# A change to a kernel

A Trainium2 kernel in Tile for eight cores. Each change is traced through the code before it is run; then its result is given, and at the end why.

## The inputs

From the reference program:

~~~python
D_MODEL = 2048
BATCH = 1
SEQ = 256
DEPTH = 2
CHUNK = 64
N_EVEN = (DEPTH + 1) // 2
N_ODD = DEPTH // 2
POOL_WIDTH = D_MODEL // 2
POOL_WINDOWS = (2, 4, 8, 16)
POOL_GROUP = POOL_WIDTH // len(POOL_WINDOWS)
GLA_HEADS = 4
GLA_DV = (D_MODEL // 2) // GLA_HEADS
GLA_DK = GLA_DV // 2
GLA_GATE_RANK = 16
GLA_TAU = 16.0
OFF_Q = POOL_WIDTH
OFF_K = OFF_Q + GLA_HEADS * GLA_DK
OFF_V = OFF_K + GLA_HEADS * GLA_DK
OFF_R = OFF_V + GLA_HEADS * GLA_DV
OFF_LR = OFF_R + GLA_HEADS * GLA_DV
P_AB = OFF_LR + GLA_GATE_RANK
MIX_AB = POOL_WIDTH + GLA_HEADS * GLA_DV
ATT_HEADS = 16
ATT_HEAD_DIM = D_MODEL // ATT_HEADS
ATT_PAST_CHUNKS = 8
REL_CLIP = 256
FFN_DIM = 5504
CONV_WIDTH = 3
ALPHA = (2.0 * DEPTH) ** 0.25
BETA = (8.0 * DEPTH) ** -0.25
LN_EPS = 1e-5
kernel_name = "hybrid_pool_gla_chunkattn_deepnorm_adaln"
_drawn_inputs = setup_float32
def setup_float32(seed: int = 0) -> dict:
    key = jax.random.key(0)
    ks = jax.random.split(key, 20)
    D = D_MODEL
    def nrm(k, shape, scale):
        return jax.random.normal(k, shape, jnp.float32) * scale
    return {
        "x": nrm(ks[0], (BATCH, SEQ, D), 1.0),
        "c": nrm(ks[1], (BATCH, D), 1.0),
        "w_ada": nrm(ks[2], (DEPTH, D, 6 * D), 0.2 * D ** -0.5),
        "b_ada": nrm(ks[3], (DEPTH, 6 * D), 0.01),
        "ln_g": 1.0 + nrm(ks[4], (DEPTH, 2, D), 0.02),
        "ln_b": nrm(ks[5], (DEPTH, 2, D), 0.02),
        "w_in_ab": nrm(ks[6], (N_EVEN, D, P_AB), D ** -0.5),
        "w_gate_lr": nrm(ks[7], (N_EVEN, GLA_GATE_RANK, GLA_HEADS * GLA_DK), GLA_GATE_RANK ** -0.5),
        "b_gate": nrm(ks[8], (N_EVEN, GLA_HEADS * GLA_DK), 0.1),
        "gla_norm_g": 1.0 + nrm(ks[9], (N_EVEN, GLA_HEADS * GLA_DV), 0.02),
        "w_pool": nrm(ks[10], (N_EVEN, len(POOL_WINDOWS), POOL_GROUP, POOL_GROUP), POOL_GROUP ** -0.5),
        "pool_scale": 1.0 + nrm(ks[11], (N_EVEN, POOL_WIDTH), 0.02),
        "w_out_ab": nrm(ks[12], (N_EVEN, MIX_AB, D), BETA * MIX_AB ** -0.5),
        "w_qkv": nrm(ks[13], (N_ODD, D, 3 * D), D ** -0.5),
        "rel_bias": nrm(ks[14], (N_ODD, ATT_HEADS, 2 * REL_CLIP + 1), 0.5),
        "w_o": nrm(ks[15], (N_ODD, D, D), BETA * D ** -0.5),
        "w_up": nrm(ks[16], (DEPTH, D, 2 * FFN_DIM), D ** -0.5),
        "conv_w": nrm(ks[17], (DEPTH, CONV_WIDTH, FFN_DIM), CONV_WIDTH ** -0.5),
        "conv_b": nrm(ks[18], (DEPTH, FFN_DIM), 0.02),
        "w_down": nrm(ks[19], (DEPTH, FFN_DIM, D), BETA * FFN_DIM ** -0.5),
    }
def setup_float32(seed=0):
    import zlib
    import numpy as np
    out = dict(_drawn_inputs(seed))
    spreads = {}
    factors = {'b_ada': 5.477,
     'w_gate_lr': 3.425,
     'b_gate': 8.0,
     'gla_norm_g': 8.0,
     'pool_scale': 8.0,
     'conv_b': 8.0}
    for name, (base, spread) in spreads.items():
        noise = np.random.default_rng([zlib.crc32(name.encode()), seed]).standard_normal(out[name].shape)
        drawn = base * np.exp(spread * noise) if base else spread * noise
        out[name] = __import__('jax').numpy.asarray(drawn.astype(out[name].dtype))
    for name, factor in factors.items():
        out[name] = (out[name] * factor).astype(out[name].dtype)
    return out
def setup_inputs():
    return {k: jnp.asarray(v).astype(jnp.bfloat16) for k, v in setup_float32(0).items()}
~~~

## The kernel

This version passes the check below. Parts that the changes do not touch are left out, as marked.

~~~python
import numpy as np
import ml_dtypes
from concourse import mybir
import concourse.bass as bass
F32 = mybir.dt.float32
BF = mybir.dt.bfloat16
I32 = mybir.dt.int32
AF = mybir.ActivationFunctionType
OP = mybir.AluOpType
AX = mybir.AxisListType
ET = mybir.EngineType
CORES = ("core_a", "core_b", "hbm")
GROUPS = [list(range(8))]
ALPHA = 4.0 ** 0.25
EPS = 1e-5
NT = 16
T = 128
OWN = 16
WINDOWS = (2, 4, 8, 16)
def input_shard_spec():
    return {
        "c": (None, CORES),
        "w_ada": (None, CORES, None),
        "w_down": (None, CORES, None),
        "conv_w": (None, None, CORES),
        "conv_b": (None, CORES),
        "w_o": (None, CORES, None),
        "rel_bias": (None, CORES, None),
    }
def _tables():
# ... lines 31 to 38 left out
    for w in WINDOWS:
# ... lines 40 to 43 left out
        m = m - (s_src == s_dst) * cnt[None, :]
        pools.append(np.concatenate([m[:128, :128], m[:128, 128:], m[128:, 128:]], axis=1))
        cnts.append((1.0 / cnt)[None, :])
    return base.astype(ml_dtypes.bfloat16), np.stack(pools).astype(ml_dtypes.bfloat16), np.stack(cnts).astype(np.float32)
def kernel(tc, ins, outs):
# ... lines 49 to 52 left out
    cnt_d = nc.inline_tensor(cnt_np, name="tbl_cnt")
    pid = nc.partition_id()
    out = outs[0]
    from contextlib import ExitStack
    with ExitStack() as es:
        W = es.enter_context(tc.sbuf_pool(name="wts", bufs=1))
        WA = es.enter_context(tc.sbuf_pool(name="wada", bufs=6))
        C = es.enter_context(tc.sbuf_pool(name="consts", bufs=1))
        A = es.enter_context(tc.sbuf_pool(name="acts", bufs=2))
        PM = es.enter_context(tc.psum_pool(name="pmm", bufs=3))
        PA = es.enter_context(tc.psum_pool(name="paux", bufs=2))
        PL = es.enter_context(tc.psum_pool(name="pln", bufs=2))
        PD = es.enter_context(tc.psum_pool(name="pada", bufs=1))
        base = C.tile([128, 384], BF, name="base")
        pmat = C.tile([128, 384], BF, name="pmat")
        icnt = C.tile([128, 256], F32, name="icnt")
        ccol = C.tile([128, 2], BF, name="ccol")
        early = W.tile([128, 3, 4096], BF, name="early", tag="wd")
        xnat = early[:, 0, :].rearrange("p (g d) -> p g d", g=2)
        xT = early[:, 1, :].rearrange("p (t k) -> p t k", t=16)
        u0 = early[:, 2, :].rearrange("p (t k) -> p t k", t=16)
        vst = [C.tile([128, 128], BF, name="vst%d" % i) for i in range(5)]
        wg = C.tile([16, 128], BF, name="wg")
        wpool = C.tile([128, 2, 128], BF, name="wpool")
        bT = C.tile([128, 2, 2, 128], BF, name="bT")
        ident = base[:, 0:128]
        anti = base[:, 128:256]
        gmask = base[:, 256:384]
        yr_ = [C.tile([128, 8, 256], BF, name="yr%d" % g) for g in range(2)]
        ug_ = [C.tile([128, 8, 256], BF, name="ug%d" % g) for g in range(2)]
        ae_ = [C.tile([128, 8, n], F32, name="ae%d" % i) for i, n in enumerate((48, 48))]
        cc = es.enter_context(tc.collective(replica_groups=GROUPS, shared_outs=[x_[:] for x_ in yr_ + ug_ + ae_], sems=21))
        es.enter_context(tc.manual_schedule(engines={ET.PE, ET.DVE, ET.Activation, ET.Pool, ET.SP}))
        nsem = [0]
        def xchg(dst, src, **kw):
            sem = cc.sems[nsem[0]]
            nsem[0] += 1
            inc = cc.remote_dma_broadcast_einops(dst, src, remote_sem=sem, **kw)
            cc.wait_inc(sem, inc, acquire=[dst])
        q2 = nc.scalar
        q2.dma_start(out=ccol[:], in_=ins["c"].rearrange("o (p k) -> p (o k)", k=2))
        q2.dma_start(out=base[:], in_=base_d[:, :])
        q2.dma_start(out=vst[1][0:96, :], in_=ins["b_ada"][0].rearrange("(r f) -> r f", f=128))
        q2.dma_start(out=vst[4][0:1, :], in_=ins["gla_norm_g"][0:1, bass.ds(pid * 128, 128)])
        q2.dma_start(out=vst[4][1:2, :], in_=ins["pool_scale"][0:1, bass.ds(pid * 128, 128)])
        q2.dma_start(out=vst[4][2:3, :], in_=ins["b_gate"][0:1, bass.ds((pid // 2) * 128, 128)])
        q1 = nc.sync
        small = [
            lambda: q1.dma_start(out=wg[:], in_=ins["w_gate_lr"][0][:, bass.ds((pid // 2) * 128, 128)]),
            lambda: q1.dma_start(out=pmat[:], in_=pool_d[:, :, :].rearrange("w a b -> (w a) b")[bass.ds((pid // 2) * 128, 128), :]),
            lambda: q1.dma_start(out=icnt[:], in_=cnt_d[:, :, :].rearrange("w o s -> (w o) s")[bass.ds(pid // 2, 1), :].broadcast_to([128, 256])),
            lambda: q1.dma_start(out=wpool[:], in_=ins["w_pool"][0].rearrange("g (k c) d -> c (g k) d", c=128)[:, bass.ds((pid // 2) * 2, 2), bass.ds((pid % 2) * 128, 128)]),
        ]
        def late_loads():
            q = nc.gpsimd
            q.dma_start(out=vst[0][0:64, :], in_=ins["ln_g"].rearrange("l i (t f) -> (l i t) f", f=128))
            q.dma_start(out=vst[0][64:128, :], in_=ins["ln_b"].rearrange("l i (t f) -> (l i t) f", f=128))
            q.dma_start(out=vst[2][0:96, :], in_=ins["b_ada"][1].rearrange("(r f) -> r f", f=128))
            q.dma_start(out=vst[3][0:24, 0:112], in_=ins["conv_w"][:, :, 0:448].rearrange("l i (r f) -> (l i) r f", f=112))
            q.dma_start(out=vst[3][24:36, 0:120], in_=ins["conv_w"][:, :, 448:688].rearrange("l i (r f) -> (l i) r f", f=120))
            q.dma_start(out=vst[3][36:44, 0:112], in_=ins["conv_b"][:, 0:448].rearrange("l (r f) -> l r f", f=112))
            q.dma_start(out=vst[3][44:48, 0:120], in_=ins["conv_b"][:, 448:688].rearrange("l (r f) -> l r f", f=120))
            for h in range(2):
                for k in range(2):
                    a = ins["rel_bias"][0, h, 129 + 128 * k:129 + 128 * k + 128]
                    ap = bass.AP(tensor=a.tensor, offset=a.offset, ap=[[1, 128], [1, 128]])
                    q.dma_start(out=bT[:, h, k, :], in_=ap)
        hist = []
        def wload(out_, in_, us):
            i = nc.sync.dma_start(out=out_, in_=in_)
            tot = us
            for j in range(len(hist) - 1, -1, -1):
                tot += hist[j][1]
                if tot > 3.8:
                    tc.add_manual_dep(i.ins, hist[j][0].ins.name, mybir.DependencyInfo(mybir.DependencyClass.Sync, mybir.DependencyReason.DATA), reason="pace")
                    break
            hist.append((i, us))
        wq = nc.sync
        wada = ins["w_ada"]
        w_in = ins["w_in_ab"][0].rearrange("(k p) n -> p k n", p=128)
        wi = W.tile([128, 16, 912], BF, name="wi", tag="mixa")
        wo_ = W.tile([128, 2, 2048], BF, name="wo_", tag="mixb")
        def load_win():
            p2 = pid // 2
            cols = [
                (896, None, 16),
                (768, p2 * 128 + 1536, 128),
                (640, p2 * 128 + 1024, 128),
                (512, pid * 128 + 3072, 128),
                (0, p2 * 256 + 2048, 256),
                (256, p2 * 256, 256),
            ]
            for dst, off, n in cols:
                for k0 in ((0, 8) if n > 16 else (0,)):
                    kn = 8 if n > 16 else 16
                    s = w_in[:, k0:k0 + kn, bass.ds(off, n)] if off is not None else w_in[:, k0:k0 + kn, 4096:4112]
                    wload(wi[:, k0:k0 + kn, dst:dst + n], s, 1.5 if n > 16 else 0.9)
                    if small:
                        small.pop(0)()
        def load_wout():
            w = ins["w_out_ab"][0]
            wload(wo_[:, 0, :], w[bass.ds(pid * 128, 128), :], 1.6)
            wload(wo_[:, 1, :], w[bass.ds(pid * 128 + 1024, 128), :], 1.6)
        JC = ((0, 336), (336, 352))
        JT = ((0, 112), (112, 112), (224, 112), (336, 112), (448, 120), (568, 120))
        def load_up(l):
            wu = ins["w_up"][l].rearrange("(k p) n -> p k n", p=128)
            ts = []
            for ci, (c0, cn) in enumerate(JC):
                g_ = W.tile([128, 16, cn], BF, name="wug%d%d" % (l, ci), tag="wug%d" % ci)
                a_ = W.tile([128, 16, cn], BF, name="wua%d%d" % (l, ci), tag="wua%d" % ci)
                for t_, off in ((g_, 5504 + c0), (a_, c0)):
                    for k0 in (0, 4, 8, 12):
                        wload(t_[:, k0:k0 + 4, :], wu[:, k0:k0 + 4, bass.ds(pid * 688 + off, cn)], 1.05)
                ts.append((g_, a_))
            return ts
        def load_down(l):
            wd = W.tile([128, 6, 2048], BF, name="wd%d" % l, tag="wd")
            w = ins["w_down"][l]
            for q in range(4):
                cs = slice(q * 512, (q + 1) * 512)
                wload(wd[0:112, 0:4, cs], w[0:448, cs].rearrange("(j p) f -> p j f", p=112), 1.45)
                wload(wd[0:120, 4:6, cs], w[448:688, cs].rearrange("(j p) f -> p j f", p=120), 0.8)
            return wd
        wqk = W.tile([128, 16, 768], BF, name="wqk", tag="mixa")
        wo2 = W.tile([128, 2, 2048], BF, name="wo2", tag="mixb")
        def load_qkv():
            w = ins["w_qkv"][0].rearrange("(k p) n -> p k n", p=128)
            for i in (1, 0, 2):
                for k0 in (0, 8):
                    wload(wqk[:, k0:k0 + 8, i * 256:(i + 1) * 256], w[:, k0:k0 + 8, bass.ds(pid * 256 + i * 2048, 256)], 1.6)
            for k in range(2):
                wload(wo2[:, k, :], ins["w_o"][0][k * 128:(k + 1) * 128, :], 1.6)
        ones = C.tile([128, 128], F32, name="ones")
        nc.vector.memset(ones[:], 1.0 / 2048.0)
        one1 = C.tile([128, 1], F32, name="one1")
        nc.vector.memset(one1[:], 1.0)
        epst = C.tile([128, 1], F32, name="epst")
        nc.vector.memset(epst[:], EPS)
        cmask = C.tile([128, 256], F32, name="cmask")
# ... lines 193 to 195 left out
        ce = C.tile([128, 2], F32, name="ce")
        nc.scalar.activation(ce[:], ccol[:], AF.Tanh, scale=0.5)
        nc.vector.tensor_scalar(ce[:], ce[:], 0.5, 0.5, op0=OP.mult, op1=OP.add)
        cond = C.tile([128, 2], BF, name="cond")
        nc.vector.tensor_tensor(cond[:], ccol[:], ce[:], OP.mult)
        modT = [C.tile([128, 96], F32, name="mod%d" % l) for l in range(2)]
        vT = [C.tile([128, 128], F32, name="vT%d" % i) for i in range(5)]
        vA_ = C.tile([128, 128], F32, name="vTalpha")
        pd_all = PD.tile([128, 448], F32, name="adaps", tag="ada")
        ada_ps = pd_all[:, 0:192].rearrange("p (l c) -> p l c", l=2)
        ada_w = {}
        def warm(n):
            for _ in range(n):
                nc.tensor.matmul(pd_all[:, 192:448], ident, base[:, 0:256], start=True, stop=True)
        def vec_t(i, rows, cols=128):
            ps = PA.tile([128, 128], BF, name="vtp", tag="aux")
            nc.tensor.transpose(ps[0:cols, 0:rows], vst[i][0:rows, 0:cols], ident[0:rows, 0:rows])
            nc.vector.tensor_copy(vT[i][0:cols, 0:rows], ps[0:cols, 0:rows])
        def ada_load(l, v, hs=(0, 1)):
            for h in hs:
                t = WA.tile([128, 2, 1024], BF, name="wa")
                c0 = v * 2048 + h * 1024
                wload(t[:], wada[l].rearrange("(p k) f -> p k f", k=2)[:, :, c0:c0 + 1024], 1.6)
                ada_w[(l, v, h)] = t
        def ada_mm(l, v, hs=(0, 1)):
            for h in hs:
                wt = ada_w.pop((l, v, h))
                for t in range(8):
                    c = v * 16 + h * 8 + t
                    for k in range(2):
                        nc.tensor.matmul(ada_ps[:, l, c:c + 1], wt[:, k, t * 128:(t + 1) * 128], cond[:, k:k + 1], start=(k == 0), stop=(k == 1))
        ngath = [0]
        def ada_gather(*parts):
            i = ngath[0]
            ngath[0] += 1
            every = ae_[i % 2]
            n = sum(v1 - v0 for _, v0, v1 in parts) * 16
            mine = A.tile([128, n], F32, name="am%d" % i, tag="am", bufs=1)
            o = 0
            for l, v0, v1 in parts:
                w = (v1 - v0) * 16
                nc.vector.tensor_copy(mine[:, o:o + w], ada_ps[:, l, v0 * 16:v1 * 16])
                o += w
            xchg(every[:, :, 0:n], mine[:], repeat="R p f -> S p R f")
            def finish():
                o = 0
                for l, v0, v1 in parts:
                    w = (v1 - v0) * 16
                    m = modT[l][:, v0 * 16:v1 * 16]
                    nc.vector.tensor_reduce(m, every[:, :, o:o + w].rearrange("p r c -> p c r"), axis=AX.X, op=OP.add)
                    nc.vector.tensor_tensor(m, m, vT[1 + l][:, v0 * 16:v1 * 16], OP.add)
                    o += w
            return finish
        def mod(l, v):
            return modT[l][:, v * 16:(v + 1) * 16]
        def lng(l, i, tab=None):
            tab = vT[0] if tab is None else tab
            return tab[:, (l * 2 + i) * 16:(l * 2 + i + 1) * 16]
        def lnb(l, i, tab=None):
            tab = vT[0] if tab is None else tab
            return tab[:, 64 + (l * 2 + i) * 16:64 + (l * 2 + i + 1) * 16]
        def cvw(l, i, j, m):
            if i < 3:
                r = (l * 3 + i) * 4 + j if j < 4 else 24 + (l * 3 + i) * 2 + j - 4
            else:
                r = 36 + l * 4 + j if j < 4 else 44 + l * 2 + j - 4
            return vT[3][0:m, r:r + 1]
        gng = C.tile([128, 1], F32, name="gng")[:]
# ... lines 264 to 266 left out
        def make_coef(l, i):
            if (l, i) == (1, 1):
                return
            ml, s_, c_ = (l, 3, 4) if i == 0 else (l + 1, 0, 1)
            sp = C.tile([128, 16], F32, name="sp%d%d" % (l, i))
            nc.vector.tensor_scalar(sp[:], mod(ml, c_), 1.0, None, op0=OP.add)
            ca = C.tile([128, 16], F32, name="ca%d%d" % (l, i))
            cb = C.tile([128, 16], F32, name="cb%d%d" % (l, i))
            nc.vector.tensor_tensor(ca[:], lng(l, i), sp[:], OP.mult)
            nc.vector.tensor_tensor(cb[:], lnb(l, i), sp[:], OP.mult)
            nc.vector.tensor_tensor(cb[:], cb[:], mod(ml, s_), OP.add)
            coef[(l, i)] = (ca, cb)
        gates = {}
        def make_gate(l, i):
            gp = C.tile([128, 16], F32, name="gp%d%d" % (l, i))
            nc.vector.tensor_scalar(gp[:], mod(l, 2 if i == 0 else 5), 1.0, None, op0=OP.add)
            gates[(l, i)] = gp
        def bc(ap):
            return ap.unsqueeze(2).broadcast_to([128, 16, OWN])
        def bck(ap):
            return ap.unsqueeze(1).broadcast_to([128, 16, OWN])
        def quad(lhs, rhs_list, yp, tq):
            ps = PM.tile([128, 4, 128], F32, name="pj", tag="mm")
            for i in range(4):
                t = tq * 4 + i
                for k, r in enumerate(rhs_list):
                    nc.tensor.matmul(ps[:, i, :], lhs(k, t), r, start=(k == 0), stop=(k == len(rhs_list) - 1))
            o = yp[:, :, tq * 4:tq * 4 + 4, :].rearrange("p s t k -> p t s k")
            i_ = ps[:].rearrange("p t (s k) -> p t s k", s=8)
            if tq % 2 == 0:
                nc.vector.tensor_copy(o, i_)
            else:
                nc.scalar.copy(o, i_)
        def new_yp():
            return A.tile([128, 8, 16, OWN], BF, name="yp", tag="yp")
        def send(g, yp):
            xchg(yr_[g][:], yp[:].rearrange("p s t k -> p s (t k)"), rearrange="R p S f -> S p R f")
        def project(lhs, rhs_list, g):
            yp = new_yp()
            for tq in range(4):
                quad(lhs, rhs_list, yp, tq)
            send(g, yp)
        xres = [None, None]
        u_of = [None, None]
        def rsqrt(y, rs, tn, between=None):
            nc.vector.tensor_scalar(y.bitcast(I32), rs.bitcast(I32), -0.5, 1597466888.0, op0=OP.mult, op1=OP.add)
            for it, c in enumerate((1.5008789, 1.5000006)):
                nc.vector.tensor_tensor(tn, y, y, OP.mult)
                if it == 0 and between is not None:
                    between()
                nc.vector.scalar_tensor_tensor(tn, tn, -0.5, rs, op0=OP.mult, op1=OP.mult)
                nc.vector.scalar_tensor_tensor(y, tn, c, y, op0=OP.add, op1=OP.mult)
        def ln(l, i, g):
            yr = yr_[g]
            ys = PL.tile([128, 16, OWN], F32, name="ys", tag="ln")
            for r in range(8):
                nc.tensor.matmul(ys[:].rearrange("p t k -> p (t k)"), ident, yr[:, r, :], start=(r == 0), stop=(r == 7))
            gp = gates[(l, i)]
            v = A.tile([128, 16, OWN], F32, name="v", tag="v", bufs=2)
            nc.vector.tensor_tensor(v[:], ys[:], bc(gp[:]), OP.mult)
            nc.vector.tensor_tensor(v[:], v[:], xres[g][:], OP.add)
            sq = A.tile([128, 16, OWN], F32, name="sq", tag="sq", bufs=1)
            nc.scalar.activation(sq[:], v[:], AF.Square)
            st = A.tile([128, 2, OWN], F32, name="st", tag="st", bufs=2)
            nc.vector.tensor_reduce(st[:, 0, :], v[:].rearrange("p t k -> p k t"), axis=AX.X, op=OP.add)
            nc.vector.tensor_reduce(st[:, 1, :], sq[:].rearrange("p t k -> p k t"), axis=AX.X, op=OP.add)
            yield
            mp = PL.tile([128, 2, OWN], F32, name="mp", tag="ln")
            nc.tensor.matmul(mp[:].rearrange("p a k -> p (a k)"), ones[:], st[:].rearrange("p a k -> p (a k)"), start=True, stop=True)
            mm = A.tile([128, 2, OWN], F32, name="mm", tag="mmv")
            nc.vector.tensor_copy(mm[:], mp[:])
            rs = A.tile([128, OWN], F32, name="rs", tag="rs")
            nc.vector.scalar_tensor_tensor(rs[:], mm[:, 0, :], -1.0, mm[:, 0, :], op0=OP.mult, op1=OP.mult)
            xm = A.tile([128, 16, OWN], F32, name="xm", tag="xm", bufs=2)
            nc.vector.tensor_tensor(xm[:], v[:], bck(mm[:, 0, :]), OP.subtract)
            nc.vector.tensor_tensor(rs[:], mm[:, 1, :], rs[:], OP.add)
            nc.vector.tensor_scalar(rs[:], rs[:], 0.0, EPS, op0=OP.max, op1=OP.add)
            y = A.tile([128, OWN], F32, name="y", tag="y")
            tn = A.tile([128, OWN], F32, name="tn", tag="tn")
            last = (l, i) == (1, 1)
            ca, cb = (lng(l, i), lnb(l, i)) if last else (coef[(l, i)][0][:], coef[(l, i)][1][:])
            tmp = A.tile([128, 16, OWN], F32, name="tmpu", tag="tmpu", bufs=1)
            rsqrt(y[:], rs[:], tn[:], lambda: nc.vector.tensor_tensor(tmp[:], xm[:], bc(ca), OP.mult))
            nc.vector.tensor_tensor(tmp[:], tmp[:], bck(y[:]), OP.mult)
            if not last:
                us = A.tile([128, 16, OWN], BF, name="us", tag="us", bufs=2)
                nc.vector.tensor_tensor(us[:], tmp[:], bc(cb), OP.add)
                ug = ug_[g]
                xchg(ug[:], us[:].rearrange("p t k -> p (t k)"), repeat="R p f -> S p R f")
                u_of[g] = lambda t: ug[:, :, t * OWN:(t + 1) * OWN]
                yield
                xr = A.tile([128, 16, OWN], F32, name="xr%d" % g, tag="xr%d" % g, bufs=1)
                nc.vector.tensor_tensor(xm[:], xm[:], bck(y[:]), OP.mult)
                nc.vector.tensor_tensor(xr[:], xm[:], bc(lng(l, i, vA_)), OP.mult)
                nc.vector.tensor_tensor(xr[:], xr[:], bc(lnb(l, i, vA_)), OP.add)
                xres[g] = xr
                return
            xf = A.tile([128, 2, OWN, 8], BF, name="xf", tag="us", bufs=2)
            for h in range(2):
                nc.vector.tensor_tensor(xf[:, h, :, :].rearrange("p k q -> p q k"), tmp[:].rearrange("p (q h) k -> p h q k", h=2)[:, h], cb.rearrange("p (q h) -> p h q", h=2)[:, h].unsqueeze(2).broadcast_to([128, 8, OWN]), OP.add)
            yield
            fo = PA.tile([128, 2, 128], BF, name="fo", tag="aux")
            for h in range(2):
                nc.tensor.transpose(fo[:, h, :], xf[:, h, :, :].rearrange("p k q -> p (k q)"), ident)
            xo = A.tile([128, 2, 128], BF, name="xo", tag="vn")
            nc.vector.tensor_copy(xo[:], fo[:])
            xe = ug_[g]
            xchg(xe[:], xo[:].rearrange("p h f -> p (h f)"), repeat="R p f -> S p R f")
            oa = out[0, g * 128:g * 128 + 128, :]
            o_ap = bass.AP(tensor=oa.tensor, offset=oa.offset, ap=[[256, 128], [16 * 2048, 8], [1, 256]])
            nc.sync.dma_start(out=o_ap, in_=xe[:])
        def go(gen, n=1):
            for _ in range(n):
                next(gen, None)
        DK = 128 ** -0.5
        def mixer0(u0, between):
            def u(k, g=None):
                return u0[:, k, :] if g is None else u0[:, k, g * 128:(g + 1) * 128]
            lp = PA.tile([16, 256], F32, name="lp", tag="aux")
            for k in range(16):
                nc.tensor.matmul(lp[:], wi[:, k, 896:912], u(k), start=(k == 0), stop=(k == 15))
            lrT = A.tile([16, 256], BF, name="lrT", tag="lrT", bufs=1)
            nc.vector.tensor_copy(lrT[:], lp[:])
            kq = PM.tile([128, 2, 256], F32, name="kq", tag="mm")
            gps = PA.tile([128, 256], F32, name="gps", tag="aux")
# ... lines 392 to 398 left out
            ab = A.tile([128, 256], F32, name="ab", tag="sq", bufs=1)
# ... lines 400 to 402 left out
            la = A.tile([128, 256], F32, name="la", tag="tmpu", bufs=1)
            nc.vector.tensor_scalar(la[:], gps[:], bgt, 0.0, op0=OP.add, op1=OP.min)
            nc.vector.tensor_tensor(la[:], la[:], ab[:], OP.subtract)
            bcum = A.tile([128, 256], F32, name="bcum", tag="v", bufs=2)
            nc.vector.tensor_tensor_scan(bcum[:], cmask[:], la[:], 0.0, op0=OP.mult, op1=OP.add)
            eb = A.tile([128, 256], F32, name="eb", tag="eb", bufs=1)
            enb = A.tile([128, 256], F32, name="enb", tag="xm", bufs=2)
            nc.scalar.activation(eb[:], bcum[:], AF.Exp, scale=1.0 / 16.0)
            nc.scalar.activation(enb[:], bcum[:], AF.Exp, scale=-1.0 / 16.0)
            pr = PM.tile([128, 256], F32, name="pr", tag="mm")
            for k in range(16):
                nc.tensor.matmul(pr[:], wi[:, k, 512:640], u(k), start=(k == 0), stop=(k == 15))
            qd = A.tile([128, 256], BF, name="qd", tag="qd", bufs=1)
            nc.vector.scalar_tensor_tensor(qd[:], kq[:, 1, :], DK, eb[:], op0=OP.mult, op1=OP.mult)
            kf = A.tile([128, 256], F32, name="kf", tag="xm", bufs=2)
            nc.vector.tensor_tensor(kf[:], kq[:, 0, :], enb[:], OP.mult)
            kb = A.tile([128, 256], BF, name="kb", tag="kb", bufs=1)
            nc.scalar.copy(kb[:], kf[:])
            kd = A.tile([128, 256], BF, name="kd", tag="kd", bufs=1)
            nc.vector.tensor_tensor(kd[:].rearrange("p (c t) -> p c t", t=64), kf[:].rearrange("p (c t) -> p c t", t=64), eb[:].rearrange("p (c t) -> p c t", t=64)[:, :, 63:64].broadcast_to([128, 4, 64]), OP.mult)
            th = A.tile([128, 256], F32, name="th", tag="sq", bufs=1)
            nc.scalar.activation(th[:], pr[:], AF.Tanh, scale=0.5)
            rc = A.tile([128, 256], F32, name="rc", tag="tmpu", bufs=1)
            nc.vector.scalar_tensor_tensor(rc[:], th[:], 1.0, pr[:], op0=OP.add, op1=OP.mult)
            vn = []
            pv = PM.tile([128, 2, 256], F32, name="pv0", tag="mm")
            for g in range(2):
                for k in range(16):
                    nc.tensor.matmul(pv[:, g, :], u(k, g), wi[:, k, 0:256], start=(k == 0), stop=(k == 15))
                t_ = A.tile([128, 256], BF, name="vn%d" % g, tag="vn")
                if g == 0:
                    nc.vector.tensor_copy(t_[:], pv[:, g, :])
                else:
                    nc.scalar.copy(t_[:], pv[:, g, :])
                vn.append(t_)
            ktp = PA.tile([128, 2, 128], BF, name="ktp", tag="aux")
            sp = PA.tile([128, 2, 128], F32, name="sp", tag="aux")
# ... lines 440 to 443 left out
            kdn = A.tile([128, 2, 128], BF, name="kdn", tag="kdn", bufs=1)
            nc.scalar.copy(kdn[:], ktp[:])
            sm = A.tile([128, 2, 128], BF, name="sm", tag="sm", bufs=1)
            nc.vector.tensor_tensor(sm[:], sp[:], gmask.unsqueeze(1).broadcast_to([128, 2, 128]), OP.mult)
            pp = PM.tile([128, 2, 256], F32, name="pp", tag="mm")
# ... lines 449 to 451 left out
            for g in range(2):
                for k in range(16):
                    nc.tensor.matmul(pp[:, g, :], u(k, g), wi[:, k, 256:512], start=(k == 0), stop=(k == 15))
                t_ = A.tile([128, 256], BF, name="pn%d" % g, tag="pn")
                nc.scalar.copy(t_[:], pp[:, g, :])
                pn.append(t_)
                if g == 0:
                    for c in range(3):
                        if c == 1:
                            warm(3)
                        up = PA.tile([128, 256], F32, name="up", tag="aux")
                        r0 = (c % 2) * 64
                        nc.tensor.matmul(up[:], kdn[r0:r0 + 64, c // 2, :], vn[c // 2][r0:r0 + 64, :], start=True, stop=True)
                        nf = A.tile([128, 256], F32, name="nf", tag="nf")
                        if c == 0:
                            nc.vector.tensor_copy(nf[:], up[:])
                        else:
                            nc.vector.scalar_tensor_tensor(nf[:], nf_old[:], eb[:, c * 64 + 63:c * 64 + 64], up[:], op0=OP.mult, op1=OP.add)
                        nb = A.tile([128, 256], BF, name="nb", tag="nb", bufs=3)
                        nc.scalar.copy(nb[:], nf[:])
                        nbs.append(nb)
                        nf_old = nf
            op_ = PL.tile([128, 2, 256], F32, name="op_", tag="ln")
# ... lines 475 to 480 left out
            dp = PA.tile([128, 2, 256], F32, name="dp", tag="aux")
            for f in range(2):
                fs = slice(f * 128, (f + 1) * 128)
                nc.tensor.matmul(dp[:, f, 0:128], pn[0][:, fs], pmat[:, 0:128], start=True, stop=True)
                nc.tensor.matmul(dp[:, f, 128:256], pn[0][:, fs], pmat[:, 128:256], start=True, stop=False)
                nc.tensor.matmul(dp[:, f, 128:256], pn[1][:, fs], pmat[:, 256:384], start=False, stop=True)
            ada_mm(0, 2)
            warm(6)
            ba = A.tile([128, 2, 2], F32, name="ba", tag="ba", bufs=1)
            for g in range(2):
                bs = A.tile([128, 6], F32, name="bs", tag="bs")
                nc.vector.bn_stats(bs[:], op_[:, g, :])
                nc.vector.bn_aggr(ba[:, g, :], bs[:])
            dd = A.tile([128, 2, 256], BF, name="dd", tag="dd", bufs=1)
            rs = A.tile([128, 3, 2], F32, name="rs0", tag="rs0", bufs=1)
            nc.vector.tensor_scalar(rs[:, 0, :], ba[:, :, 1], EPS, None, op0=OP.add)
            rsqrt(rs[:, 1, :], rs[:, 0, :], rs[:, 2, :], lambda: nc.vector.tensor_tensor(dd[:], dp[:], icnt[:].unsqueeze(1).broadcast_to([128, 2, 256]), OP.mult))
            yap = PA.tile([128, 256], F32, name="yap", tag="aux")
            for f in range(2):
                nc.tensor.matmul(yap[:], wpool[:, f, :], dd[:, f, :], start=(f == 0), stop=(f == 1))
            warm(10)
            ya = A.tile([128, 256], BF, name="ya", tag="ya", bufs=1)
            nc.scalar.activation(ya[:], yap[:], AF.Copy, scale=psc)
            on = A.tile([128, 2, 128], BF, name="on", tag="on", bufs=1)
            otp = PA.tile([128, 2, 128], BF, name="otp", tag="aux")
            yb = A.tile([128, 256], BF, name="yb", tag="yb", bufs=1)
            for g in range(2):
                nc.vector.tensor_scalar(on[:, g, :], op_[:, g, bass.ds((pid % 2) * 128, 128)], ba[:, g, 0:1], rs[:, 1, g:g + 1], op0=OP.subtract, op1=OP.mult)
            for g in range(2):
                gs = slice(g * 128, (g + 1) * 128)
                nc.tensor.transpose(otp[:, g, :], on[:, g, :], ident)
                warm(3)
                nc.vector.scalar_tensor_tensor(yb[:, gs], otp[:, g, :], gng, rc[:, gs], op0=OP.mult, op1=OP.mult)
                project(lambda k, t: wo_[:, k, t * 128:(t + 1) * 128], [ya[:, gs], yb[:, gs]], g)
                if g == 0:
                    ada_mm(0, 3)
                    ada_mm(0, 4)
                    between()
        kT = [C.tile([128, 256], BF, name="kT%d" % h) for h in range(2)]
        vA = C.tile([128, 2, 256], BF, name="vA")
        def mixer1(g):
            u = u_of[g]
            pq = PM.tile([128, 4, 128], F32, name="pq", tag="mm")
            for i, c0 in enumerate((256, 384, 0, 128)):
                for k in range(16):
                    nc.tensor.matmul(pq[:, i, :], wqk[:, k, c0:c0 + 128], u(k), start=(k == 0), stop=(k == 15))
                if i == 1:
                    for h in range(2):
                        nc.vector.tensor_copy(kT[h][:, g * 128:(g + 1) * 128], pq[:, h, :])
            qT = A.tile([128, 2, 128], BF, name="qT", tag="qT")
            nc.scalar.activation(qT[:], pq[:, 2:4, :], AF.Copy, scale=DK)
            yield
            pv = PM.tile([128, 2, 128], F32, name="pv", tag="mm")
            for i in range(2):
                for k in range(16):
                    nc.tensor.matmul(pv[:, i, :], wqk[:, k, 512 + i * 128:640 + i * 128], u(k), start=(k == 0), stop=(k == 15))
            vt = A.tile([128, 2, 128], BF, name="vt", tag="vt")
            nc.vector.tensor_copy(vt[:], pv[:])
            nk = (g + 1) * 128
            oT = A.tile([128, 2, 128], BF, name="oT", tag="oT")
            ss = []
            for h in range(2):
                s_ = PA.tile([128, 256], F32, name="s_", tag="aux")
                for b in range(g + 1):
                    nc.tensor.matmul(s_[:, b * 128:(b + 1) * 128], qT[:, h, :], kT[h][:, b * 128:(b + 1) * 128], start=True, stop=False)
                    nc.tensor.matmul(s_[:, b * 128:(b + 1) * 128], bT[:, h, g - b, :], anti, start=False, stop=True)
                ss.append(s_)
            pbs = []
            for h in range(2):
                s_ = ss[h]
                mx = A.tile([128, 1], F32, name="mx", tag="mx")
                nc.vector.tensor_reduce(mx[:], s_[:, 0:nk], axis=AX.X, op=OP.max, negate=True)
                p_ = A.tile([128, 256], F32, name="p_", tag="nf")
                sm_ = A.tile([128, 1], F32, name="sm_", tag="sm_")
                nc.scalar.activation(p_[:, 0:nk], s_[:, 0:nk], AF.Exp, bias=mx[:], accum_out=sm_[:])
                pbs.append((p_, sm_))
            pvt = PL.tile([128, 2, 128], BF, name="pvt", tag="ln")
            for i in range(2):
# ... lines 559 to 561 left out
            for h in range(2):
                p_, sm_ = pbs[h]
                nc.vector.reciprocal(sm_[:], sm_[:])
                pb = A.tile([128, 256], BF, name="pb", tag="pb")
                nc.vector.tensor_scalar(pb[:, 0:nk], p_[:, 0:nk], sm_[:], None, op0=OP.mult)
                pTs.append(pb)
            for h in range(2):
                pt = PA.tile([128, 2, 128], BF, name="pt", tag="aux")
                for b in range(g + 1):
                    nc.tensor.transpose(pt[:, b, :], pTs[h][:, b * 128:(b + 1) * 128], ident)
                pT = A.tile([128, 2, 128], BF, name="pT", tag="pT")
                nc.vector.tensor_copy(pT[:, 0:g + 1, :], pt[:, 0:g + 1, :])
                pTs[h] = pT
            yield
            for h in range(2):
                po = PA.tile([128, 128], F32, name="po", tag="aux")
                for b in range(g + 1):
                    nc.tensor.matmul(po[:], vA[:, b, h * 128:(h + 1) * 128], pTs[h][:, b, :], start=(b == 0), stop=(b == g))
                nc.scalar.copy(oT[:, h, :], po[:])
            yield
            project(lambda k, t: wo2[:, k, t * 128:(t + 1) * 128], [oT[:, 0, :], oT[:, 1, :]], g)
        hist_ = C.tile([128, 2, 6, 2], F32, name="hist_")
        nc.vector.memset(hist_[:], 0.0)
        class Ffn:
            def __init__(self, l, g, wts):
                self.l, self.g, self.wts, self.u = l, g, wts, u_of[g]
                self.hT = A.tile([128, 6, 128], BF, name="hT", tag="hT")
            def up(self, j):
                l, g, u, hT = self.l, self.g, self.u, self.hT
                jo, m = JT[j]
                gt, at = self.wts[j // 3]
                c0 = jo - JC[j // 3][0]
                pf = PM.tile([128, 2, 128], F32, name="pf", tag="mm")
                for w, t_ in ((0, gt), (1, at)):
                    for k in range(16):
                        nc.tensor.matmul(pf[0:m, w, :], t_[:, k, c0:c0 + m], u(k), start=(k == 0), stop=(k == 15))
                gt_ = A.tile([128, 130], F32, name="gb", tag="gb")
                gb = gt_[0:m, :]
                o = 0
                nc.scalar.copy(gb[:, 2:130], pf[0:m, 0, :])
                if g == 0:
                    nc.vector.memset(gb[:, 0:2], 0.0)
                    nc.gpsimd.tensor_copy(hist_[0:m, l, j, :], gb[:, 128:130])
                else:
                    nc.vector.tensor_copy(gb[:, 0:2], hist_[0:m, l, j, :])
                t1 = A.tile([128, 128], F32, name="t1", tag="s0")
                nc.scalar.activation(t1[0:m, :], pf[0:m, 0, :], AF.Identity, bias=cvw(l, 3, j, m), scale=cvw(l, 2, j, m))
                nc.vector.scalar_tensor_tensor(t1[0:m, :], gb[:, o + 1:o + 129], cvw(l, 1, j, m), t1[0:m, :], op0=OP.mult, op1=OP.add)
                nc.vector.scalar_tensor_tensor(t1[0:m, :], gb[:, o:o + 128], cvw(l, 0, j, m), t1[0:m, :], op0=OP.mult, op1=OP.add)
                ge = A.tile([128, 128], F32, name="ge", tag="s1")
                nc.scalar.activation(ge[0:m, :], t1[0:m, :], AF.Gelu_apprx_tanh)
                nc.vector.tensor_tensor(hT[0:m, j, :], pf[0:m, 1, :], ge[0:m, :], OP.mult)
            def down(self, wd, q0=0, q1=4):
                if q0 == 0:
                    self.yp = new_yp()
                for q in range(q0, q1):
                    quad(lambda k, t: wd[0:JT[k][1], k, t * 128:(t + 1) * 128], [self.hT[0:JT[j][1], j, :] for j in range(6)], self.yp, q)
                if q1 == 4:
                    send(self.g, self.yp)
        nc.vector.memset(vst[3][:], 0.0)
        ada_load(0, 0)
        ada_load(0, 1)
        for g in range(2):
            wload(xnat[:, g, :], ins["x"][0][128 * g:128 * (g + 1), :], 1.6)
        load_win()
        load_wout()
        warm(8)
        ada_mm(0, 0)
        warm(5)
        ada_mm(0, 1)
        vec_t(1, 96)
        warm(4)
        fin = ada_gather((0, 0, 2))
        late_loads()
        for g in range(2):
            for tq in range(4):
                ps = PM.tile([128, 4, 128], BF, name="xtp", tag="mm")
# ... lines 639 to 642 left out
                if g == 0 and tq % 2 == 0:
                    nc.vector.tensor_copy(o, ps[:])
                else:
                    nc.scalar.copy(o, ps[:])
        fin()
        sc1p = C.tile([128, 16], F32, name="sc1p")
        nc.vector.tensor_scalar(sc1p[:], mod(0, 1), 1.0, None, op0=OP.add)
        for t in range(16):
            for g in range(2):
                gs = slice(g * 128, (g + 1) * 128)
                if g == 0 or t % 4 == 0:
                    nc.vector.tensor_scalar(u0[:, t, gs], xT[:, t, gs], sc1p[:, t:t + 1], modT[0][:, t:t + 1], op0=OP.mult, op1=OP.add)
                else:
                    nc.scalar.activation(u0[:, t, gs], xT[:, t, gs], AF.Identity, scale=sc1p[:, t:t + 1], bias=modT[0][:, t:t + 1])
        warm(12)
        for g in range(2):
            xres[g] = A.tile([128, 16, OWN], F32, name="xr%d" % g, tag="xr%d" % g, bufs=1)
            nc.vector.tensor_scalar(xres[g][:], xT[:, :, bass.ds(pid * 16 + g * 128, 16)], ALPHA, None, op0=OP.mult)
        for v in (2, 3, 4):
            ada_load(0, v)
        fins = []
        mixer0(u0, lambda: fins.append(ada_gather((0, 2, 5))))
        fin = fins[0]
        vec_t(0, 128)
        vec_t(2, 96)
# ... lines 668 to 671 left out
        up0 = load_up(0)
        ada_load(0, 5)
        dn0 = load_down(0)
        ada_load(1, 0)
        fin()
        make_gate(0, 0)
        lA, lB = ln(0, 0, 0), ln(0, 0, 1)
        go(lA)
        make_coef(0, 0)
        warm(8)
        go(lA)
        warm(14)
        go(lB)
        warm(8)
        go(lB)
        fA, fB = Ffn(0, 0, up0), Ffn(0, 1, up0)
        fA.up(0)
        go(lA)
        fA.up(1)
        go(lB)
        for j in range(2, 6):
            fA.up(j)
        for j in range(3):
            fB.up(j)
        ada_mm(0, 5)
        fA.down(dn0)
        ada_mm(1, 0)
        ada_load(1, 1)
        load_qkv()
        fB.up(3)
        ada_mm(1, 1)
        fin = ada_gather((0, 5, 6), (1, 0, 2))
        ada_load(1, 2)
        ada_load(1, 3)
        ada_load(1, 4)
        fB.up(4)
        fin()
        make_gate(0, 1)
        make_coef(0, 1)
        lA, lB = ln(0, 1, 0), ln(0, 1, 1)
        go(lA)
        fB.up(5)
        go(lA)
        fB.down(dn0)
        mA = mixer1(0)
        go(mA)
        go(lA)
        go(lB)
        go(mA)
        go(lB)
        go(mA)
        ada_mm(1, 2)
        ada_mm(1, 3)
        go(mA)
        go(lB)
        up1 = load_up(1)
        ada_load(1, 5)
        dn1 = load_down(1)
        mB = mixer1(1)
        ada_mm(1, 4)
        fin = ada_gather((1, 2, 5))
        go(mB)
        fin()
        make_gate(1, 0)
        make_coef(1, 0)
        lA, lB = ln(1, 0, 0), ln(1, 0, 1)
        go(lA)
        go(mB)
        go(lA)
        go(mB, 2)
        go(lA)
        ada_mm(1, 5)
        fin = ada_gather((1, 5, 6))
        fA = Ffn(1, 0, up1)
        fA.up(0)
        fA.up(1)
        go(lB)
        fA.up(2)
        go(lB)
        fB = Ffn(1, 1, up1)
        fA.up(3)
        go(lB)
        fA.up(4)
        fA.up(5)
        for j in range(3):
            fB.up(j)
        fin()
        make_gate(1, 1)
        fA.down(dn1)
        lA, lB = ln(1, 1, 0), ln(1, 1, 1)
        fB.up(3)
        fB.up(4)
        go(lA)
        fB.up(5)
        go(lA)
        fB.down(dn1, 0, 2)
        go(lA)
        fB.down(dn1, 2, 4)
        go(lB, 3)
~~~

## The check

Each version is built for the chip and then run in the instruction-level simulator with its race detector on. The run must end, and the outputs must be finite and agree with the reference within bounds. A version can fail by a data race, a semaphore race, a deadlock, NaN or inf, wrong values, a read of memory that it has not written, or a refusal by the build. The simulator fills memory that was never written with NaN and refuses most reads of bytes that still belong to an earlier tile. Tile gives a tile its slot at its first write; tiles of one tag take their slots in the order in which the code first writes them, while other ready work may be reordered; a deadlock over slots is found when the kernel is built.

## Change 1, to the kernel above

~~~diff
--- before.py
+++ after.py
@@ -56,7 +56,7 @@
     from contextlib import ExitStack
     with ExitStack() as es:
         W = es.enter_context(tc.sbuf_pool(name="wts", bufs=1))
-        WA = es.enter_context(tc.sbuf_pool(name="wada", bufs=6))
+        WA = es.enter_context(tc.sbuf_pool(name="wada", bufs=12))
         C = es.enter_context(tc.sbuf_pool(name="consts", bufs=1))
         A = es.enter_context(tc.sbuf_pool(name="acts", bufs=2))
         PM = es.enter_context(tc.psum_pool(name="pmm", bufs=3))
@@ -81,7 +81,7 @@
         yr_ = [C.tile([128, 8, 256], BF, name="yr%d" % g) for g in range(2)]
         ug_ = [C.tile([128, 8, 256], BF, name="ug%d" % g) for g in range(2)]
         ae_ = [C.tile([128, 8, n], F32, name="ae%d" % i) for i, n in enumerate((48, 48))]
-        cc = es.enter_context(tc.collective(replica_groups=GROUPS, shared_outs=[x_[:] for x_ in yr_ + ug_ + ae_], sems=21))
+        cc = es.enter_context(tc.collective(replica_groups=GROUPS, shared_outs=[x_[:] for x_ in yr_ + ug_ + ae_], sems=22))
         es.enter_context(tc.manual_schedule(engines={ET.PE, ET.DVE, ET.Activation, ET.Pool, ET.SP}))
         nsem = [0]
         def xchg(dst, src, **kw):
@@ -118,12 +118,12 @@
                     ap = bass.AP(tensor=a.tensor, offset=a.offset, ap=[[1, 128], [1, 128]])
                     q.dma_start(out=bT[:, h, k, :], in_=ap)
         hist = []
-        def wload(out_, in_, us):
+        def wload(out_, in_, us, lim=3.3):
             i = nc.sync.dma_start(out=out_, in_=in_)
             tot = us
             for j in range(len(hist) - 1, -1, -1):
                 tot += hist[j][1]
-                if tot > 3.8:
+                if tot > lim:
                     tc.add_manual_dep(i.ins, hist[j][0].ins.name, mybir.DependencyInfo(mybir.DependencyClass.Sync, mybir.DependencyReason.DATA), reason="pace")
                     break
             hist.append((i, us))
@@ -146,13 +146,14 @@
                 for k0 in ((0, 8) if n > 16 else (0,)):
                     kn = 8 if n > 16 else 16
                     s = w_in[:, k0:k0 + kn, bass.ds(off, n)] if off is not None else w_in[:, k0:k0 + kn, 4096:4112]
-                    wload(wi[:, k0:k0 + kn, dst:dst + n], s, 1.5 if n > 16 else 0.9)
+                    wload(wi[:, k0:k0 + kn, dst:dst + n], s, 1.5 if n > 16 else 0.9, 4.6)
                     if small:
                         small.pop(0)()
         def load_wout():
             w = ins["w_out_ab"][0]
-            wload(wo_[:, 0, :], w[bass.ds(pid * 128, 128), :], 1.6)
-            wload(wo_[:, 1, :], w[bass.ds(pid * 128 + 1024, 128), :], 1.6)
+            for k in range(2):
+                for h in range(2):
+                    wload(wo_[:, k, h * 1024:(h + 1) * 1024], w[bass.ds(pid * 128 + k * 1024, 128), h * 1024:(h + 1) * 1024], 0.8)
         JC = ((0, 336), (336, 352))
         JT = ((0, 112), (112, 112), (224, 112), (336, 112), (448, 120), (568, 120))
         def load_up(l):
@@ -171,18 +172,20 @@
             w = ins["w_down"][l]
             for q in range(4):
                 cs = slice(q * 512, (q + 1) * 512)
-                wload(wd[0:112, 0:4, cs], w[0:448, cs].rearrange("(j p) f -> p j f", p=112), 1.45)
-                wload(wd[0:120, 4:6, cs], w[448:688, cs].rearrange("(j p) f -> p j f", p=120), 0.8)
+                for j in (0, 2):
+                    wload(wd[0:112, j:j + 2, cs], w[j * 112:(j + 2) * 112, cs].rearrange("(j p) f -> p j f", p=112), 0.73)
+                wload(wd[0:120, 4:6, cs], w[448:688, cs].rearrange("(j p) f -> p j f", p=120), 0.78)
             return wd
         wqk = W.tile([128, 16, 768], BF, name="wqk", tag="mixa")
         wo2 = W.tile([128, 2, 2048], BF, name="wo2", tag="mixb")
         def load_qkv():
             w = ins["w_qkv"][0].rearrange("(k p) n -> p k n", p=128)
             for i in (1, 0, 2):
-                for k0 in (0, 8):
-                    wload(wqk[:, k0:k0 + 8, i * 256:(i + 1) * 256], w[:, k0:k0 + 8, bass.ds(pid * 256 + i * 2048, 256)], 1.6)
+                for k0 in (0, 4, 8, 12):
+                    wload(wqk[:, k0:k0 + 4, i * 256:(i + 1) * 256], w[:, k0:k0 + 4, bass.ds(pid * 256 + i * 2048, 256)], 0.8)
             for k in range(2):
-                wload(wo2[:, k, :], ins["w_o"][0][k * 128:(k + 1) * 128, :], 1.6)
+                for h in range(2):
+                    wload(wo2[:, k, h * 1024:(h + 1) * 1024], ins["w_o"][0][k * 128:(k + 1) * 128, h * 1024:(h + 1) * 1024], 0.8)
         ones = C.tile([128, 128], F32, name="ones")
         nc.vector.memset(ones[:], 1.0 / 2048.0)
         one1 = C.tile([128, 1], F32, name="one1")
@@ -211,17 +214,17 @@
             ps = PA.tile([128, 128], BF, name="vtp", tag="aux")
             nc.tensor.transpose(ps[0:cols, 0:rows], vst[i][0:rows, 0:cols], ident[0:rows, 0:rows])
             nc.vector.tensor_copy(vT[i][0:cols, 0:rows], ps[0:cols, 0:rows])
-        def ada_load(l, v, hs=(0, 1)):
-            for h in hs:
-                t = WA.tile([128, 2, 1024], BF, name="wa")
-                c0 = v * 2048 + h * 1024
-                wload(t[:], wada[l].rearrange("(p k) f -> p k f", k=2)[:, :, c0:c0 + 1024], 1.6)
+        def ada_load(l, v):
+            for h in range(4):
+                t = WA.tile([128, 2, 512], BF, name="wa")
+                c0 = v * 2048 + h * 512
+                wload(t[:], wada[l].rearrange("(p k) f -> p k f", k=2)[:, :, c0:c0 + 512], 0.8)
                 ada_w[(l, v, h)] = t
-        def ada_mm(l, v, hs=(0, 1)):
-            for h in hs:
+        def ada_mm(l, v):
+            for h in range(4):
                 wt = ada_w.pop((l, v, h))
-                for t in range(8):
-                    c = v * 16 + h * 8 + t
+                for t in range(4):
+                    c = v * 16 + h * 4 + t
                     for k in range(2):
                         nc.tensor.matmul(ada_ps[:, l, c:c + 1], wt[:, k, t * 128:(t + 1) * 128], cond[:, k:k + 1], start=(k == 0), stop=(k == 1))
         ngath = [0]
@@ -485,6 +488,7 @@
                 nc.tensor.matmul(dp[:, f, 128:256], pn[0][:, fs], pmat[:, 128:256], start=True, stop=False)
                 nc.tensor.matmul(dp[:, f, 128:256], pn[1][:, fs], pmat[:, 256:384], start=False, stop=True)
             ada_mm(0, 2)
+            fin02 = ada_gather((0, 2, 3))
             warm(6)
             ba = A.tile([128, 2, 2], F32, name="ba", tag="ba", bufs=1)
             for g in range(2):
@@ -516,6 +520,8 @@
                     ada_mm(0, 3)
                     ada_mm(0, 4)
                     between()
+                    fin02()
+                    make_gate(0, 0)
         kT = [C.tile([128, 256], BF, name="kT%d" % h) for h in range(2)]
         vA = C.tile([128, 2, 256], BF, name="vA")
         def mixer1(g):
@@ -525,8 +531,9 @@
                 for k in range(16):
                     nc.tensor.matmul(pq[:, i, :], wqk[:, k, c0:c0 + 128], u(k), start=(k == 0), stop=(k == 15))
                 if i == 1:
-                    for h in range(2):
-                        nc.vector.tensor_copy(kT[h][:, g * 128:(g + 1) * 128], pq[:, h, :])
+                    yield
+            for h in range(2):
+                nc.vector.tensor_copy(kT[h][:, g * 128:(g + 1) * 128], pq[:, h, :])
             qT = A.tile([128, 2, 128], BF, name="qT", tag="qT")
             nc.scalar.activation(qT[:], pq[:, 2:4, :], AF.Copy, scale=DK)
             yield
@@ -661,7 +668,7 @@
         for v in (2, 3, 4):
             ada_load(0, v)
         fins = []
-        mixer0(u0, lambda: fins.append(ada_gather((0, 2, 5))))
+        mixer0(u0, lambda: fins.append(ada_gather((0, 3, 5))))
         fin = fins[0]
         vec_t(0, 128)
         vec_t(2, 96)
@@ -673,14 +680,13 @@
         ada_load(0, 5)
         dn0 = load_down(0)
         ada_load(1, 0)
+        lA, lB = ln(0, 0, 0), ln(0, 0, 1)
+        go(lA)
         fin()
-        make_gate(0, 0)
-        lA, lB = ln(0, 0, 0), ln(0, 0, 1)
-        go(lA)
         make_coef(0, 0)
         warm(8)
         go(lA)
-        warm(14)
+        warm(12)
         go(lB)
         warm(8)
         go(lB)
@@ -691,46 +697,45 @@
         go(lB)
         for j in range(2, 6):
             fA.up(j)
-        for j in range(3):
-            fB.up(j)
+        fA.down(dn0)
+        fB.up(0)
         ada_mm(0, 5)
-        fA.down(dn0)
         ada_mm(1, 0)
         ada_load(1, 1)
         load_qkv()
-        fB.up(3)
+        fB.up(1)
         ada_mm(1, 1)
         fin = ada_gather((0, 5, 6), (1, 0, 2))
-        ada_load(1, 2)
-        ada_load(1, 3)
-        ada_load(1, 4)
-        fB.up(4)
+        for v in (2, 3, 4):
+            ada_load(1, v)
+        fB.up(2)
         fin()
         make_gate(0, 1)
         make_coef(0, 1)
         lA, lB = ln(0, 1, 0), ln(0, 1, 1)
         go(lA)
+        fB.up(3)
+        go(lA)
+        fB.up(4)
+        go(lA)
         fB.up(5)
-        go(lA)
         fB.down(dn0)
         mA = mixer1(0)
+        go(mA, 2)
+        go(lB)
         go(mA)
-        go(lA)
         go(lB)
         go(mA)
         go(lB)
-        go(mA)
+        up1 = load_up(1)
+        dn1 = load_down(1)
         ada_mm(1, 2)
+        ada_load(1, 5)
         ada_mm(1, 3)
-        go(mA)
-        go(lB)
-        up1 = load_up(1)
-        ada_load(1, 5)
-        dn1 = load_down(1)
-        mB = mixer1(1)
         ada_mm(1, 4)
         fin = ada_gather((1, 2, 5))
-        go(mB)
+        mB = mixer1(1)
+        go(mB, 2)
         fin()
         make_gate(1, 0)
         make_coef(1, 0)
@@ -740,8 +745,6 @@
         go(lA)
         go(mB, 2)
         go(lA)
-        ada_mm(1, 5)
-        fin = ada_gather((1, 5, 6))
         fA = Ffn(1, 0, up1)
         fA.up(0)
         fA.up(1)
@@ -755,11 +758,13 @@
         fA.up(5)
         for j in range(3):
             fB.up(j)
-        fin()
-        make_gate(1, 1)
+        ada_mm(1, 5)
+        fin = ada_gather((1, 5, 6))
         fA.down(dn1)
         lA, lB = ln(1, 1, 0), ln(1, 1, 1)
         fB.up(3)
+        fin()
+        make_gate(1, 1)
         fB.up(4)
         go(lA)
         fB.up(5)
~~~

### Trace

1. Hunks in order.
 - WA: `bufs=6` to `12`.
 - `cc`: `sems=21` to `22`.
 - `wload`: new `lim` (3.3 by default; `load_win` passes 4.6).
 - `load_wout`, `load_down`, `load_qkv`: the same regions in more pieces (`wo_`, `wd`, `wqk`, `wo2`).
 - `ada_load`/`ada_mm`: four tiles of [128,2,512] per v instead of two of [128,2,1024].
 - `mixer0`: new gather `(0,2,3)`, then `fin02()` and `make_gate(0,0)` after `between()`, which now gathers `(0,3,5)`.
 - `mixer1`: a `yield` at `i == 1`; the kT copies move below the loop.
 - Main sequence: loads, `up`, `down`, `ln`, `mixer1` and gather calls reordered.

2. WA space. Old: 6 × 2 × 1024 × 2 B = 24576 B per partition. New: 12 × 2 × 512 × 2 B = 24576 B. Nothing grows.

3. Do WA slots wait on a later consumer? Twelve slots hold three v's, so each load needs the `ada_mm` of the v three places earlier.
 - `(0,3)` needs `(0,0)`, multiplied before the load.
 - `(0,5)` needs `(0,2)`, in `mixer0`.
 - `(1,2)` needs `(0,5)`, which precedes it.
 - `(1,4)` needs `(1,1)`, which precedes it.
 - `(1,5)` needs `(1,2)`: the new text is `ada_mm(1, 2)` and then `ada_load(1, 5)`.
 Every release comes earlier in the code, so no cycle forms.

4. Indices of the split pieces.
 - `ada_mm`: `c = v*16 + h*4 + t`, h=0..3, t=0..3, covers 16 columns. The weight slice for t=3 is 384:512 of 512.
 - `load_down`: j=0 takes rows 0:224 and j=2 rows 224:448, into `wd[0:112, j:j+2]`; rows 448:688 are as before.
 - `wqk`: k0 = 0, 4, 8, 12, four each, makes 16.
 - `wo_`, `wo2`: h halves 0:1024 and 1024:2048.
 All bytes read later are loaded under the same names.

5. Pacing. For 0.8 loads the sum runs 0.8, 1.6, 2.4, 3.2, 4.0, so the dependency goes to the fourth load back. For 1.5 with limit 4.6 it goes to the third back. Each points at an older instruction of the same stream, so no cycle is possible.

6. Reused W tags. `load_up(1)` needs the last read of `up0`, which is `fB.up(5)`; `load_down(1)` needs `fB.down(dn0)`. Both stand before the loads in the new sequence. `load_qkv` takes `mixa`/`mixb` after `mixer0`. These close.

7. Gathers and `ae_`. The order is: 0 `(0,0,2)` in ae0, 1 `(0,2,3)` in ae1, 2 `(0,3,5)` in ae0, 3 `(0,5,6),(1,0,2)` in ae1 with n=48, 4 `(1,2,5)` in ae0 with n=48, 5 `(1,5,6)` in ae1. All widths fit 48.
 Could gather 2 overwrite a peer's ae0 before that peer's first `fin()` has read it? The sender's own `fin02()` comes after `between()`, so the DVE read does not order it. What remains is `cc.wait_inc(sem, inc, acquire=[dst])`, called inside each `xchg`, and the collective's own signalling for `shared_outs`. If the wait for gather 1 stands in the issuing queue ahead of gather 2, each peer has sent gather 1, and its DVE copied that data after its first `fin()`. The printed lines do not show where the wait sits, so this stays a small risk.

8. `am` has one buffer: gather 2's `mine` copy waits for gather 1's send to have read it, and that send needs nothing later. `fin02` writes `modT[0][:, 32:48]` using `vT[1]`, filled by `vec_t(1, 96)`. `make_gate(0,0)` reads those columns, and the first `go(lA)` finds `gates[(0,0)]`. `make_coef(0,0)` follows `fin()`, before the second `go(lA)` looks `coef` up. Names and bytes are in place.

9. The ada bank: 448 fp32 is 1792 B, one bank. Each column's k=0,1 pair is issued consecutively, so a `warm` with `start=True` never falls inside an open group. The Trainium skill says that such a start clears bits and not data, so finished columns survive.

10. `mixer1`: how many `next` calls does it need now? Printed yields: the new one at `i == 1`, one after `qT`, one after the `pT` loop, one after the `oT` copies. That is four, and `project(...)` follows the fourth, so the fifth `next` runs it. Before, three yields and four calls. The unseen lines 559 to 561 sit between `for i in range(2):` and the `for h` loop that follows it; any yield there would raise both counts alike, and the passing code's four calls fit three yields.

11. Calls on `mB`: `go(mB, 2)`, then the unchanged `go(mB)`, then `go(mB, 2)`: five. `project` for g=1 runs.

12. Calls on `mA`: `go(mA, 2)`, `go(lB)`, `go(mA)`, `go(lB)`, `go(mA)`, `go(lB)`, and then `up1 = load_up(1)`. The two old calls around `ada_mm(1, 2)` and `ada_mm(1, 3)` are both removed: one before the first, one after the second. The total is 2+1+1 = 4. Call 1 stops after the K matmuls, 2 after `qT`, 3 after `pT`, 4 after `oT`. No fifth call exists, so `project(... wo2 ..., [oT[:, 0, :], oT[:, 1, :]], 0)` is never emitted.

13. Consequence for `yr_[0]`. Its writes are `mixer0`'s send for g=0, `fA.down(dn0)`, then the missing one, then `fA.down(dn1)`. The next reader is the first step of `ln(1, 0, 0)`, which sums `yr[:, r, :]` over r. It finds the layer-0 FFN partial sums again. Those bytes are finite and written, so no NaN and no unwritten read arises. Group 0's attention output never reaches the residual; the old FFN output is added under the layer-1 gate instead.

14. Does the missing send cause a race or hang first? Every core runs the same list, so no core waits for an increment that nobody sends: the wait is skipped with the send. Semaphores used: 6 gathers + 7 sends + 6 `us` + 2 `xe` = 21 of 22, one unused. The send also told peers that this core was done with `ug_[0]`. The next overwrite of `ug_[0]` is in `ln(1, 0, 0)`, behind `fin()` of gather 4. Each peer sends gather 4 after `ada_mm(1, 4)`, which follows its `pv` matmuls on the PE, and matmuls complete in program order by the Trainium skill. That reuse stays ordered.

15. The other `ln` generators get three calls each: `lA` of (0,1) around `fB.up(3)` and `fB.up(4)`, `lB` three times. `fA.down(dn0)` follows all six `fA.up`. `fin()` for gather 5 precedes `make_gate(1,1)`, which precedes the first `go(lA)` of (1,1).

16. Weighing. The dropped projection is certain on every schedule: tokens 0 to 127 lose the layer-1 attention term and receive a stale term of similar scale, and the error continues through the FFN, far beyond bf16 rounding. The ae0 reuse of step 7 would be met earlier but is only possible. The forecast is finite, wrong output.

Verdict before the run: it gives wrong values (chance of passing: 3 in 100).

### Result

The version failed with a data race.

~~~text
concourse.bass_interp.WorkerRaceCondition: Worker process crashed during simulation: 1 (exit code 1), 2 (exit code 1), 3 (exit code 1), 4 (exit code 1), 5 (exit code 1), 6 (exit code 1), 7 (exit code 1), 8 (exit code 1)
Worker 1 raised bass_rust.RaceCondition: Multi-core race on ae0_142: prior op issued by core 0, current op issued by core 7 (detected on core 0)
WRITE(ae0_142) without proper synchronization with prior op READ(ae0_142) which is core 0 DVE instruction #17, but this WRITE is only synchronized with core 0 DVE instructions through #14.
Prior Instruction I-376 : DVE TensorReduce wait:S[DMAHOSTGEN0_88]>=16 out=[dt.float32@mod0_176_set:[[96, 128], [1, 32]]] in=[dt.float32@ae0_142_set:[[384, 128], [1, 32], [48, 8]]] op=AluOpType.add axis=AxisListType.X  update:S[DVE_88]++1 layer=timed_kernel
Current Instruction I-866 :  PL RemoteDMABroadcastHostgenTriggerAnt wait:S[DVE_88]>=76 out=[dt.float32@ae0_142_set:[[384, 128], [48, 8], [1, 32]]] in=[dt.float32@am2_864_set:[[32, 128], [1, 32]]] contiguous_bytes=128 remote_sem=104 remote_sem_name=collective_3_88 local_sem_update=SyncUpdate(sync_type='semaphore', id=123, ant_name='DMAHOSTGEN0_88', update_mode='sem-add-imm', update_value=16, update_reg=None) src_stride_d=0 src_stride_i=262144 src_stride_j=0 dst_stride_s=192 dst_stride_i=262144 dst_stride_j=0 dim_i=128 dim_j=1 dst_shared=False cce=0 cce_dtype=0 replica_group_size=8 port_peer_onl [cut]
Prior Instruction Traceback:
File "kernel.py", line 654, in kernel
fin()
File "kernel.py", line 248, in finish
nc.vector.tensor_reduce(m, every[:, :, o:o + w].rearrange("p r c -> p c r"), axis=AX.X, op=OP.add)
Current Instruction Traceback:
File "kernel.py", line 671, in kernel
mixer0(u0, lambda: fins.append(ada_gather((0, 3, 
~~~

## Trying a fix

Step 7 names it: core 7's gather 2, `I-866`, rewrites `ae0_142` unordered after core 0's DVE #17, `I-376`, in the first `fin()`; ordering reaches only #14. Calling `fin02()` before `between()` supplies the missing order. Step 12's lost fifth `mA` call is mended too.

~~~diff
--- before.py
+++ after.py
@@ -520,7 +520,7 @@
                     ada_mm(0, 3)
                     ada_mm(0, 4)
-                    between()
                     fin02()
                     make_gate(0, 0)
+                    between()
         kT = [C.tile([128, 256], BF, name="kT%d" % h) for h in range(2)]
         vA = C.tile([128, 2, 256], BF, name="vA")
@@ -728,4 +728,5 @@
         go(mA)
         go(lB)
+        go(mA)
         up1 = load_up(1)
         dn1 = load_down(1)
~~~

`fin02()` now waits for every peer's gather 1, copied after that peer's first `fin()`, and gather 2's copy follows on DVE. Gather 1 needs nothing later, so no waiting cycle forms. The fifth `mA` step restores the eighth `send`: 6 gathers, 8 sends, 6 `us` and 2 `xe` use all 22 semaphores. No tile grows. Left-out lines or a hidden exchange race remain the risk; a pass is likely. Chance of passing: 87 in 100.

The patched version passed the check.

The run confirms both edits together; neither was tested alone, and the patched version was not run on a chip. The patch cures the race by real order and restores the missing projection. It gives up an overlap: the DVE now waits for gather 1 before it copies the data of gather 2. A third `ae_` buffer, with the index taken modulo 3, is another place for the first repair; the missing `go(mA)` could also stand after `ada_mm(1, 2)`. The second alternative was not run.

## Why change 1 failed

The index `every = ae_[i % 2]` gives gathers 0 and 2 one buffer, and the added gather made the one in `between()` number 2. By the tools' source, `wait_inc` as called here only declares a count: it gates this core's later accesses to the buffers in `acquire=` and holds no engine. Before it pushed gather 2, a core had acquired nothing that a peer sent after that peer's first `fin()`.

Before the change, gather 2 was `(0, 5, 6), (1, 0, 2)`. By then each core had run `ln`, whose reads of `yr` acquire pushes that peers made after that `fin()`.

The second fault has its own rule: code after the last `yield` runs only at one more `next` than there are yields, and `mA` was a call short.

On a chip, core 0 would have to lag by nearly all of `mixer0` before its reduce was overwritten, and nothing printed shows that, so only the checker objects.

The trace in hindsight. Step 7 reached the right place and asked the right question, then left it at "The printed lines do not show where the wait sits, so this stays a small risk". It assumed that `cc.wait_inc(sem, inc, acquire=[dst])` might hold the issuing queue ahead of gather 2. The call has no `block_collective=True`, so it holds nothing. The first access that waits for gather 1 is the read in `fin02()`, printed after `between()`. Listing what a core had acquired between its first `fin()` and gather 2's push would have given nothing from any peer.

Step 16 then ranked this as "only possible". The detector judges ordering, not timing, so the report was certain, and it comes before any comparison of outputs.

Steps 10 to 13 hold on recount, but the race stopped the failing run before it could show that wrong value. The patched version makes the fifth call, just before `up1 = load_up(1)`.

To carry over. When a change shifts the use of shared receive buffers, check for each reuse that the push is ordered after every peer's last read of the buffer, for instance because the sender has already read something that each peer sent after that read; a default `wait_inc` on another buffer holds no engine, so it does not by itself order the push.
